# A change to a kernel

A Trainium2 kernel in raw Bass. Each change is traced through the code before it is run; then its result is given, and at the end why.

## The inputs

From the reference program:

~~~python
D_MODEL = 1024
BATCH = 1
SEQ = 256
DEPTH = 2
N_A = DEPTH // 2
PLE_DIM = 256
NORM_EPS = 1e-6
L2_EPS = 1e-6
GDN_QK_HEADS = 8
GDN_V_HEADS = 16
GDN_HEAD_DIM = 128
GDN_CONV = 4
GDN_CHUNK = 64
GDN_QK_W = GDN_QK_HEADS * GDN_HEAD_DIM
GDN_V_W = GDN_V_HEADS * GDN_HEAD_DIM
GDN_CONV_W = 2 * GDN_QK_W + GDN_V_W
GDN_IN_W = GDN_CONV_W + GDN_V_W + 2 * GDN_V_HEADS
NSA_HEADS = 16
NSA_GROUPS = 4
NSA_HEAD_DIM = 64
NSA_REP = NSA_HEADS // NSA_GROUPS
CMP_BLOCK = 32
CMP_STRIDE = 16
CMP_HIDDEN = 256
SEL_BLOCK = 64
SEL_TOPK = 16
WINDOW = 512
Q_BLOCK = 128
FORCED_SCORE = 1e4
NSA_Q_W = NSA_HEADS * NSA_HEAD_DIM
NSA_QG_W = NSA_Q_W + 3 * NSA_HEADS
NSA_KV_W = 6 * NSA_GROUPS * NSA_HEAD_DIM
FFN_HIDDEN = ((8 * D_MODEL + 3 * 256 - 1) // (3 * 256)) * 256
kernel_name = "yoco_gdn_nsa_hybrid"
_drawn_inputs = setup_inputs
def setup_inputs(seed: int = 0) -> dict:
    key = jax.random.key(seed)
    ks = jax.random.split(key, 24)
    f32 = jnp.float32
    n_b = DEPTH - N_A
    def nrm(k, shape, fan_in):
        return jax.random.normal(k, shape, f32) * (fan_in ** -0.5)
    def gain(k, shape):
        return 1.0 + 0.05 * jax.random.normal(k, shape, f32)
    dt = jnp.exp(jax.random.uniform(ks[10], (N_A, GDN_V_HEADS), f32, math.log(1e-3), math.log(1e-1)))
    return {
        "x": jax.random.normal(ks[0], (BATCH, SEQ, D_MODEL), f32),
        "p": jax.random.normal(ks[1], (DEPTH, BATCH, SEQ, PLE_DIM), f32),
        "mix_pre_norm": gain(ks[2], (DEPTH, D_MODEL)),
        "mix_post_norm": gain(ks[3], (DEPTH, D_MODEL)),
        "ffn_pre_norm": gain(ks[4], (DEPTH, D_MODEL)),
        "ffn_post_norm": gain(ks[5], (DEPTH, D_MODEL)),
        "gdn_w_in": nrm(ks[6], (N_A, D_MODEL, GDN_IN_W), D_MODEL),
        "gdn_conv_w": nrm(ks[7], (N_A, GDN_CONV, GDN_CONV_W), GDN_CONV),
        "gdn_a_log": jnp.log(jax.random.uniform(ks[8], (N_A, GDN_V_HEADS), f32, 1.0, 16.0)),
        "gdn_dt_bias": dt + jnp.log(-jnp.expm1(-dt)),
        "gdn_o_norm": gain(ks[9], (N_A, GDN_HEAD_DIM)),
        "gdn_w_out": nrm(ks[11], (N_A, GDN_V_W, D_MODEL), GDN_V_W),
        "kv_norm": gain(ks[12], (D_MODEL,)),
        "kv_w": nrm(ks[13], (D_MODEL, NSA_KV_W), D_MODEL),
        "cmp_pos": 0.1 * jax.random.normal(ks[14], (2, CMP_BLOCK, NSA_HEAD_DIM), f32),
        "cmp_w1": nrm(ks[15], (2, CMP_BLOCK * NSA_HEAD_DIM, CMP_HIDDEN), CMP_BLOCK * NSA_HEAD_DIM),
        "cmp_w2": nrm(ks[16], (2, CMP_HIDDEN, NSA_HEAD_DIM), CMP_HIDDEN),
        "nsa_w_qg": nrm(ks[17], (n_b, D_MODEL, NSA_QG_W), D_MODEL),
        "nsa_w_o": nrm(ks[18], (n_b, NSA_Q_W, D_MODEL), NSA_Q_W),
        "ffn_w_in": nrm(ks[19], (DEPTH, D_MODEL, 2 * FFN_HIDDEN), D_MODEL),
        "ffn_w_out": nrm(ks[20], (DEPTH, FFN_HIDDEN, D_MODEL), FFN_HIDDEN),
        "ple_w_in": nrm(ks[21], (DEPTH, PLE_DIM, D_MODEL), PLE_DIM),
        "ple_w_gate": nrm(ks[22], (DEPTH, D_MODEL, D_MODEL), D_MODEL),
    }
def setup_inputs(seed=0):
    import zlib
    import numpy as np
    out = dict(_drawn_inputs(seed))
    spreads = {}
    factors = {}
    for name, (base, spread) in spreads.items():
        noise = np.random.default_rng([zlib.crc32(name.encode()), seed]).standard_normal(out[name].shape)
        drawn = base * np.exp(spread * noise) if base else spread * noise
        out[name] = __import__('jax').numpy.asarray(drawn.astype(out[name].dtype))
    for name, factor in factors.items():
        out[name] = (out[name] * factor).astype(out[name].dtype)
    return out
~~~

## The kernel

This version passes the check below. Parts that the changes do not touch are left out, as marked.

~~~python
from contextlib import ExitStack
import concourse.bass as bass
from concourse import mybir
P = 128
T = 256
TT = T // P
DM = 1024
KD = DM // P
HK, HV, HD = 8, 16, 128
CONVW = (2 * HK + HV) * HD
FFN = 2816
KF = FFN // P
# ... lines 13 to 23 left out
LV = 7
# ... lines 25 to 54 left out
def build(nc, x, p, mix_pre_norm, mix_post_norm, ffn_pre_norm, ffn_post_norm, gdn_w_in, gdn_conv_w, gdn_a_log,
          gdn_dt_bias, gdn_o_norm, gdn_w_out, kv_norm, kv_w, cmp_pos, cmp_w1, cmp_w2, nsa_w_qg, nsa_w_o,
          ffn_w_in, ffn_w_out, ple_w_in, ple_w_gate, out):
    with ExitStack() as ctx:
# ... lines 59 to 96 left out
        masks = sb("level_masks", [P, LV, P])
# ... lines 98 to 114 left out
        gdn = sb("gdn", [P, 12800])
# ... lines 116 to 145 left out
        dE = ar(2, 4, P)
        dQ = ar(2, 4, P)
        dA = ar(2, 4, P)
# ... lines 149 to 189 left out
        def bank(b, *shape):
            n = 1
            for v in shape:
                n *= v
            v = ps[:, b, 0:n]
            names = "abcd"[:len(shape)]
            return v.rearrange(f"p ({' '.join(names)}) -> p {' '.join(names)}", **dict(zip(names, shape))) \
                if len(shape) > 1 else v
# ... lines 198 to 206 left out
        S = {}
        for name in ("wt_act wt_dve hi_done lo_done hi_first lo_first unit_done x_in x_in1 w_first vec0_in vec_in small_in gain_in "
# ... lines 209 to 212 left out
                     "gtri_done kq_ps dA_ps dA_ex dQ_ps dQ_ex qs_ps qs_sb a_sb qk_sb kt_ps ktok_sb vt_ps bv_sb w_init "
                     "y_ps y_sb t_ps t_sb ap_sb wp_sb zq_hi zq_lo hi_half wq_hi mk_dve p0_act mx0_dve z_ps w_upd u_ps vn_sb fv_sb s_ps s_sb ks_ps r1_sb o_ps o_sb o_sq on_dve on_root on_rec ot_sb "
# ... lines 215 to 232 left out
        def cargs(v):
            return (ACT.Copy,) if v == 0 else ()
# ... lines 235 to 348 left out
        def _(pool):
# ... lines 350 to 380 left out
            for v in range(1, LV):
# ... lines 382 to 399 left out
        def _(pe):
            mm = nc.tensor.matmul
            def transpose(o, i):
                return nc.tensor.transpose(o, i, ident[:, :])
# ... lines 404 to 502 left out
                    last = mm(bank(b, TT, P)[:, a, :], rcol[:, a:a + 1].to_broadcast([P, P]), ident[:, :], start=True,
                              stop=True)
                last.then_inc(S["rb_ps"], 1)
            def head_sums(u):
                pe.wait_ge(S["l2_sq"], u + 1)
                for tile in range(2):
                    n = 2 * u + tile
                    last = mm(ps[0:16, 0, 0:T], selt[:, 15 - n:31 - n], scr[:, n, :], start=n == 0, stop=n == 15,
                              skip_group_check=True)
                if u == 7:
                    last.then_inc(S["sum_ps"], 1)
            for k in range(KD):
                pe.wait_ge(S["xlo_done"], k + 1)
                if k == 0:
                    pe.wait_ge(S["lo_first"], 1)
                if k == 4:
                    pe.wait_ge(S["lo_done"], 1)
                for tile in range(2):
                    last = unit_products(0, QKV_BANKS[0], x_hi, x_lo, tile, k, k == 0 and tile == 0, k == KD - 1)
            last.then_inc(S["unit_done"], 1)
            pe.wait_ge(S["vec_in"], 16 * 7)
            transpose(bank(5, 4, P)[:, 0, :], rows)
            transpose(bank(5, 4, P)[:, 1, :], crows).then_inc(S["vec_ps"], 1)
            for u in range(1, 2 * PAIRS["qkv"]):
                if u >= 4:
                    pe.wait_ge(S["conv_done"], u - 3)
                stage_unit("qkv", u % 2, x_hi, x_lo, u // 2, QKV_BANKS[u % 4])
                if 2 <= u < 10:
                    head_sums(u - 2)
                if u == 5:
                    pe.wait_ge(S["wt_dve"], 2)
                    logit_rows(0, 2 * HV, 6, x_hi, x_lo)
                if u == 7:
                    pe.wait_ge(S["vec_sb"], 2)
                    logit_cols(2 * HV, 5, 1, S["ba_ps"])
                if u == 11:
                    pe.wait_ge(S["sum_sb"], 1)
                    for a in range(TT):
                        last = nc.tensor.transpose(bank(4, TT, 16)[:, a, :], tkr[0:16, token(a)], ident[0:16, 0:16])
                    last.then_inc(S["sumt_ps"], 1)
            pe.wait_ge(S["ba_dve"], N_DECAY)
            pe.wait_ge(S["cst_pool"], N_CST)
            gflat = gdec.rearrange("p a h -> p (a h)")
            mm(bank(6, 2, 32)[:, 0, :], tri_le[:, :], gflat, start=True, stop=True)
            mm(bank(6, 2, 32)[:, 1, :], tri_gt[:, :], gflat, start=True, stop=True).then_inc(S["cum_ps"], 1)
            def decay_rows(j, c):
                pe.wait_ge(S["gtri_done"], 2 * j + c + 1)
                if c == 0 and j >= 2:
                    pe.wait_ge(S["olo_done"], 2 * j - 2)
                o = bank((0, 4)[c], 4, P)
                mm(o, causb[:, :], over(identb[:, :], 1, 4), start=True, stop=False, skip_group_check=True)
                mm(o, tri_gr[:, :], gtri[:, 0, c], start=False, stop=False, skip_group_check=True)
                mm(o, tri_gr[:, :], gtri[:, 1, c], start=False, stop=True, skip_group_check=True).then_inc(S["dA_ps"], 1)
            def delta(j):
                def keys(c):
                    if c == 0:
                        pe.wait_ge(S["silu_done"], (10, 13, 14, 16)[j])
                    if j == 0:
                        pe.wait_ge(S["conv_done"], 15)
                    elif c == 1:
                        pe.wait_ge(S["qs_sb"], j)
                    for i in range(2):
                        k_, q_ = qkvT[:, HK + 2 * j + i, token(c)], qkvT[:, 2 * j + i, token(c)]
                        mm(bank(2 + c, 4, P)[:, i, :], k_, k_, start=True, stop=True)
# ... lines 567 to 577 stand in the diff
                        pe.wait_ge(S["zs_sb"], 2 * j)
                    else:
                        pe.wait_ge(S["conv_done"], 16)
                        pe.wait_ge(S["cum_act"], 2)
                    for n in range(4):
                        last = transpose(bank(6 + c, 4, P)[:, n, :], qkvT[:, 2 * HK + 4 * j + n, token(c)])
                    last.then_inc(S["vt_ps"], 1)
                def a_turned(c):
                    pe.wait_ge(S["dA_ex"], 2 * j + 2)
                    pe.wait_ge(S["a_sb"], 2 * j + c + 1)
                    for n in range(4):
                        last = transpose(bank((4, 0)[c], 4, P)[:, n, :], dA[:, c, n, :])
                    last.then_inc(S["y_ps"], 1)
                def y_products(v, c):
                    pe.wait_ge(S["w_upd"], 14 * j + 2 * (v - 1) + c + 1)
                    pe.wait_ge(S["ap_sb"], 6 * j + v)
                    for n in range(2):
                        a_ = Ap[:, v % 2, 4 * c + 2 * n:4 * c + 2 * n + 2, :].rearrange("p h b -> p (h b)")
                        last = mm(bank((4, 0)[c], 2, P)[:, n, :], a_, odd(W[:, c, 2 * n:2 * n + 2, :], 1 << v), start=True,
                                  stop=True)
                    last.then_inc(S["y_ps"], 1)
# ... lines 599 to 604 stand in the diff
                    last.then_inc(S["t_ps"], 1)
                def z_products(v, c):
                    pe.wait_ge(S["y_sb"], 14 * j + 2 * v + c + 1)
                    pe.wait_ge(S["t_sb"], 12 * j + 2 * (v - 1) + c + 1)
                    if v == 1:
                        pe.wait_ge(S["qk_sb"], 2 * j + c + 1)
                    for n in range(2):
                        last = mm(bank(2 + c, 2, P)[:, n, :], TTp[:, c, n, :], yb[:, c, n, :], start=True, stop=True)
                    last.then_inc(S["z_ps"], 1)
                def z_part(part):
                    q, kk = divmod(part, 4)
                    if kk < 3:
                        pe.wait_ge(S["zq_lo"], 3 * (2 * j + q) + kk + 1)
                    else:
                        pe.wait_ge(S["lo_done"], U0["z"] + 2 * j + q + 1)
                    for a in range(TT):
                        if part == 0:
                            pe.wait_ge(S["bv_sb"], 2 * j + 1 + a)
                        last = token_products(q, 4, 6 + a, x_tok, a, kk, 4 * q, q == 0, q == 1)
                    if kk == 3:
                        last.then_inc(S["unit_done"], 1)
                if j == 0:
                    decay_rows(0, 0)
                    decay_rows(0, 1)
                decay_cols(0)
                keys(0)
                decay_cols(1)
                keys(1)
                values_turned(0)
                a_turned(0)
                pe.wait_ge(S["dQ_ex"], 2 * j + 1)
                for c in range(2):
                    for i in range(2):
                        last = transpose(bank(5, 2, 2, P)[:, c, i, :], qkvT[:, HK + 2 * j + i, token(c)])
                last.then_inc(S["kt_ps"], 1)
                a_turned(1)
                values_turned(1)
                for v in range(1, LV):
                    y_products(v, 0)
                    if v > 1:
                        z_products(v - 1, 1)
                    turned(v, 0)
                    z_part(v - 1)
                    z_products(v, 0)
                    y_products(v, 1)
                    turned(v, 1)
                z_part(6)
                z_products(LV - 1, 1)
                pe.wait_ge(S["w_upd"], 14 * j + 13)
                for n in range(4):
                    last = mm(bank(4, 4, P)[:, n, :], W[:, 0, n, :], bv[:, 0, n, :], start=True, stop=True)
                last.then_inc(S["u_ps"], 1)
                if j:
                    o_turned(j - 1, (5, 0))
                pe.wait_ge(S["fv_sb"], j + 1)
                for n in range(4):
                    last = mm(bank(2, 4, P)[:, n, :], ktok[:, 0, n // 2, :], bv[:, 0, n, :], start=True, stop=True)
                last.then_inc(S["s_ps"], 1)
                z_part(7)
                pe.wait_ge(S["vn_sb"], 2 * j + 1)
                pe.wait_ge(S["s_sb"], j + 1)
                for n in range(4):
                    last = mm(bank(4, 4, P)[:, n, :], qkvT[:, HK + 2 * j + n // 2, P:T], Ss[:, n, :], start=True, stop=True)
                last.then_inc(S["ks_ps"], 1)
                for n in range(4):
                    last = mm(bank(1, 4, P)[:, n, :], dQ[:, 0, n, :], vn[:, 0, n, :], start=True, stop=True)
                last.then_inc(S["o_ps"], 1)
                if j < 3:
                    decay_rows(j + 1, 0)
# ... lines 674 to 685 left out
                pe.wait_ge(S["o_sb"], 2 * j + 1)
# ... lines 687 to 930 left out
        def _(act):
# ... lines 932 to 936 left out
            def split(stage, q, i=0):
# ... lines 938 to 945 left out
                elif stage.startswith("gate") and q == 0 and isinstance(i, int) and i == 0:
                    act.wait_ge(S["unit_done"], U0[stage] - 2)
                elif not isinstance(u, int) or u >= 2:
                    act.wait_ge(S["unit_done"], u - 1)
                c0 = DM * q if stage.startswith("pin") else 0
                A(whi[:, place(stage, q), c0:c0 + n], ring_raw(u) if stage == "qkv" else raw[:, q, 0:n],
                  ACT.Copy).then_inc(S["hi_done"], 1)
            def split_halves(stage, q):
                act.wait_ge(landed[q], 16 * U0[stage] + 16 + 16 * q - RING_OFF)
                act.wait_ge(S["unit_done"], U0[stage] + q - 1)
                for part, done in ((slice(0, 2 * NW), "hi_half"), (slice(2 * NW, 4 * NW), "hi_done")):
                    A(whi[:, place(stage, q), part], raw[:, q, part], ACT.Copy).then_inc(S[done], 1)
# ... lines 958 to 966 left out
            def x_item(n, dst, src, scale=None):
                if n >= 2:
                    act.wait_ge(S["xlo_done"], n - 1)
                if scale is None:
                    A(dst, src, ACT.Copy).then_inc(S["xhi_done"], 1)
                else:
                    A(dst, src, ACT.Copy, scale=scale).then_inc(S["xhi_done"], 1)
# ... lines 974 to 1005 left out
            table(ACT.Sqrt)
            for a in range(TT):
                act.wait_ge(S["x_in" if a == 0 else "x_in1"], 16)
                A(junk[:, a], h[:, a, :], ACT.Square, accum_out=ssq[:, 2, a:a + 1]).then_inc(S["h_sq"], 1)
            act.wait_ge(S["h_sq"], 2)
            A(rcol[:, :], ssq[:, 2, :], ACT.Sqrt, bias=epsc[:, 0:1], scale=1.0 / DM).then_inc(S["pre_root"], 1)
            act.wait_ge(S["rcol_done"], 1)
            A(xn[:, 0, :], h[:, 0, :], ACT.Copy, scale=rcol[:, 0:1]).then_inc(S["xn_act"], 1)
            act.wait_ge(S["mixg_sb"], 1)
            for k in range(KD):
                act.wait_ge(S["xt_ps"], k + 1)
                A(xhi[:, k, :], bank((k + 1) % 8, T), ACT.Copy, scale=mixg[:, k:k + 1]).then_inc(S["xhi_done"], 1)
                if k == 1:
                    act.wait_ge(S["w_first"], 16)
                    A(whi[:, 0, 0:4 * UW], raw[:, 0, 0:4 * UW], ACT.Copy).then_inc(S["hi_first"], 1)
                if k == 3:
                    act.wait_ge(landed[0], 16)
                    A(whi[:, 0, 4 * UW:], raw[:, 0, 4 * UW:], ACT.Copy).then_inc(S["hi_done"], 1)
            split("qkv", 1)
            table(ACT.Silu)
            def taps(u):
                act.wait_ge(S["unit_done"], u + 1)
                if u >= 4:
                    act.wait_ge(S["silu_done"], u - 3)
                else:
                    act.wait_ge(S["vec_sb"], 2)
                for n in range(2):
                    A(acc[:, u % 4, n, :], bank(QKV_BANKS[u % 4], 2, T)[:, n, :], ACT.Copy,
                      scale=cw[:, 3, 2 * u + n:2 * u + n + 1]).then_inc(S["tap_done"], 1)
            def silu_qkv(u):
                act.wait_ge(S["conv_done"], u + 1)
                A(qkvT[:, 2 * u:2 * u + 2, :], acc[:, u % 4], ACT.Silu).then_inc(S["silu_done"], 1)
                if u < HK:
                    act.wait_ge(S["silu_done"], u + 1)
                    A(scr[:, 2 * u:2 * u + 2, :], qkvT[:, 2 * u:2 * u + 2, :], ACT.Square).then_inc(S["l2_sq"], 1)
            for u in range(14):
                split("qkv", u % 2, (u + 2) // 2)
                taps(u)
                if u:
                    silu_qkv(u - 1)
                if u == 3:
                    act.wait_ge(S["small_in"], 16 * 9)
                    A(wtok[:, 0, :, 0:2 * HV], wba, ACT.Copy).then_inc(S["wt_act"], 1)
                    A(wtok[:, 0, :, 2 * HV:], wgt, ACT.Copy).then_inc(S["wt_act"], 1)
                if u == 11:
                    act.wait_ge(S["ba_dve"], 4)
                    A(sm[2], sm[2], ACT.Exp, scale=-1.0).then_inc(S["ba_act"], 1)
                    A(alog[:, :], alog[:, :], ACT.Exp).then_inc(S["ba_act"], 1)
                    A(sm[6], balog[:, :, 0:HV], ACT.Exp, scale=-1.0).then_inc(S["ba_act"], 1)
                    table(ACT.Silu)
            act.wait_ge(S["l2_dve"], 3)
            A(kr, kk, ACT.Sqrt).then_inc(S["l2_root"], 1)
            table(ACT.Exp)
            def quarter(u, part):
                q = u % 2
                if part == 0:
                    act.wait_ge(landed[q], 16 * (u - q) + 16 + 16 * q - RING_OFF)
                    act.wait_ge(S["unit_done"], u - 1)
                c4 = slice(part * 512, (part + 1) * 512)
                A(whi[:, q, c4], raw[:, q, c4], ACT.Copy).then_inc(S["hi_done" if part == 3 else "zq_hi"], 1)
            def z_quarter(m):
                if m < 32:
                    quarter(U0["z"] + m // 4, m % 4)
            taps(14)
# ... lines 1070 to 1075 stand in the diff
            def delta(j):
                def turned(v, c):
                    act.wait_ge(S["t_ps"], 12 * j + 2 * (v - 1) + c + 1)
                    A(TTp[:, c], bank((5, 1)[c], 2, P), ACT.Copy).then_inc(S["t_sb"], 1)
                def w_packed(v, c):
                    act.wait_ge(S["w_upd"], 14 * j + 2 * (v - 1) + c + 1)
                    act.wait_ge(S["w_init"], 2 * j + c + 1)
                    A(Wp[:, c].rearrange("p n (h i) -> p (n h) i", i=64).rearrange("p h (m b) -> p h m b", b=1 << v),
                      even(W[:, c], 1 << v), ACT.Copy).then_inc(S["wp_sb"], 1)
                def a_packed(v):
                    if v == 1:
                        act.wait_ge(S["a_sb"], 2 * j + 2)
                    else:
                        act.wait_ge(S["y_ps"], 14 * j + 2 * v - 2)
                    A(Ap[:, v % 2].rearrange("p h (m b) -> p h m b", b=1 << v),
                      even(dA.rearrange("p c h i -> p (c h) i"), 1 << v), ACT.Copy).then_inc(S["ap_sb"], 1)
                if j:
                    act.wait_ge(S["u_ps"], 2 * j)
                for c in range(2):
                    A(even(W[:, c], 1), even(over(ident[:, :], 1, 4), 1), ACT.Copy).then_inc(S["w_init"], 1)
                if j == 0:
                    decay_a(0, 0)
# ... lines 1098 to 1106 stand in the diff
                for v in range(1, LV):
                    w_packed(v, 0)
# ... lines 1109 to 1120 stand in the diff
                if j:
                    o_split_hi_part(j - 1, (5, 0))
                act.wait_ge(S["s_ps"], j + 1)
                A(Ss, bank(2, 4, P), ACT.Copy).then_inc(S["s_sb"], 1)
                if j < 3:
                    silu_qkv(13 + j)
                else:
                    table(ACT.Silu)
                act.wait_ge(S["unit_done"], U0["z"] + 2 * j + 2)
                for a in range(TT):
                    A(zs[:, a], bank(6 + a, 4, P), ACT.Silu).then_inc(S["zs_sb"], 1)
# ... lines 1132 to 1148 stand in the diff
                A(dE[:, c], bank((0, 4)[c], 4, P), ACT.Exp).then_inc(S["dA_ex"], 1)
            def o_first(j):
                act.wait_ge(S["o_ps"], 2 * j + 1)
                if j:
                    act.wait_ge(S["ot_ps"], 2 * j)
                A(osb[:, 0], bank(1, 4, P), ACT.Copy).then_inc(S["o_sb"], 1)
            def q_state(j):
                act.wait_ge(S["qs_ps"], j + 1)
                for n in range(4):
                    last = A(osb[:, 1, n, :], bank(3, 4, P)[:, n, :], ACT.Copy, scale=einc[:, 1, 4 * j + n:4 * j + n + 1])
                last.then_inc(S["qs_sb"], 1)
            def o_squares(c, j):
                act.wait_ge(S["o_sb"], 2 * j + c + 1)
                if j or c:
                    act.wait_ge(S["o_sq"], 2 * j + c)
                for n in range(4):
                    last = A(osq[:, n, :], osb[:, c, n, :], ACT.Square, accum_out=ost[:, 0, c, n:n + 1])
                last.then_inc(S["o_sq"], 1)
            def o_split_hi_part(j, banks):
                for half in range(2):
                    act.wait_ge(S["ot_ps"], 2 * j + half + 1)
                    A(osplit[:, 2 * HK + 4 * j + 2 * half:2 * HK + 4 * j + 2 * half + 2, :], bank(banks[half], 2, T), ACT.Copy,
                      scale=vecs[:, ONORM:ONORM + 1]).then_inc(S["ohi_done"], 1)
            for j in range(4):
                delta(j)
            act.wait_ge(S["on_dve"], 4)
            A(ost[:, 1], ost[:, 1], ACT.Sqrt).then_inc(S["on_root"], 1)
            def o_split_hi(u):
                if u == 2:
                    o_split_hi_part(3, (4, 5))
            def ffn_and_ple(layer):
                blocks, x0, hb, n = 11 * layer, (8, 44)[layer], 12 * layer, 1 + 2 * layer
                fin_, fout_, pin_, gate_ = (f"{v}{layer}" for v in ("fin", "fout", "pin", "gate"))
                def x_part(a, ks):
                    for k in ks:
                        act.wait_ge(S["ht_ps"], 1 + 6 * layer + a)
                        x_item(x0 + (k // 4) * 8 + a * 4 + k % 4, xhi[:, k, a * P:(a + 1) * P],
                               bank(4 + 2 * a + k % 2, 4, P)[:, k // 2, :], gain(FFNPRE[layer], k))
                def silu_part(i, par, a):
                    if a == 0:
                        act.wait_ge(S["fin_ps"], i + (blocks + 1))
                    else:
                        act.wait_ge(S["unit_done"], i * 2 + (U0[fin_] + 2))
                    A(sil[:, par, a, :], bank(2 * par + a, 2, T)[:, 0, :], ACT.Silu,
                      scale=rcol[:, a:a + 1]).then_inc(S["sg_done"], 1)
                def hidden_hi(i, par):
                    act.wait_ge(S["tr_ps"], i + (blocks + 1))
                    A(big[:, bass.ds(i * 2, 2), :], bank(4 + par, 2, T), ACT.Copy).then_inc(S["fhi_done"], 1)
                def block_(i, par, previous):
                    if previous:
                        split(fin_, 0, i + 1)
                        hidden_hi(i - 1, 1 - par)
                    silu_part(i, par, 0)
                    silu_part(i, par, 1)
                    split(fin_, 1, i + 1)
                x_part(0, range(4))
                split_halves(fin_, 1)
                x_part(1, range(4))
                x_part(0, range(4, 8))
                x_part(1, range(4, 8))
                split(fin_, 0, 1)
                pre_norm(2 + 2 * layer, lambda a: hb + 2 * a + 2)
                table(ACT.Silu)
# ... lines 1212 to 1216 left out
                def extra(u):
                    if u == 2:
                        hidden_hi(10, 0)
                    if u == 3:
                        act.wait_ge(S["pt_ps"], layer + 1)
                        A(phl[:, 0:2, :], bank(6, 2, T), ACT.Copy).then_inc(S["phi_done"], 1)
# ... lines 1223 to 1263 left out
            A(vtk[:, 0], bank(2, 2, T), ACT.Copy, scale=rcol[:, 0:1]).then_inc(S["v_sb"], 1)
            split("kv", 1, 1)
            A(vtk[:, 1], bank(3, 2, T), ACT.Copy, scale=rcol[:, 1:2]).then_inc(S["v_sb"], 1)
            act.wait_ge(S["rb_ps"], 1)
            A(rpre[:, :], bank(1, T), ACT.Copy).then_inc(S["rpre_done"], 1)
            A(rq, bank(1, T), ACT.Copy, scale=ND ** -0.5).then_inc(S["rpre_done"], 1)
# ... lines 1270 to 1278 left out
            A(hpre[0:61, :], ps[0:61, 4, 0:256], ACT.Copy).then_inc(S["hb_sb"], 1)
# ... lines 1280 to 1291 left out
            def cmp_copy(hf, b):
                act.wait_ge(S["pct_ps"], hf + 1)
                A(pct[0:60, 2 * hf:2 * hf + 2, :], ps[0:60, b, 0:512].rearrange("p (a b) -> p a b", a=2),
                  ACT.Copy).then_inc(S["pct_sb"], 1)
# ... lines 1296 to 1310 left out
            def turned(p, e):
                if p >= 2:
                    act.wait_ge(S["av_ps"], p - 1)
                for b in range(2):
                    act.wait_ge(S["ptr_ps"], 4 * p + 2 * e + b + 1)
                    A(pts[:, p % 2, e, b], bank(6 + b, 3, P), ACT.Copy).then_inc(S["pts_act"], 1)
            def out_hi(p):
                act.wait_ge(S["av_ps"], p + 1)
                A(big[:, p, :], bank(p % 2, T), ACT.Copy).then_inc(S["ahi"], 1)
            def wo_quarter(m):
# ... lines 1321 to 1325 left out
                A(whi[:, place("wo", u), c4], raw[:, u, c4], ACT.Copy).then_inc(S["hi_done" if part == 3 else "wq_hi"], 1)
# ... lines 1327 to 1351 left out
        def _(dve):
# ... lines 1353 to 1459 left out
                ba(stt(out=sm[1], in0=sm[5], scalar=2.0, in1=sm[1], op0=ALU.mult, op1=ALU.add))
                done()
                ba(stt(out=gdec, in0=sm[1], scalar=-1.0, in1=over(alog[:, :], 1, TT), op0=ALU.mult, op1=ALU.mult))
                done()
                ba(V.tensor_copy(ghl[:, 0], gdec))
                done()
                ba(V.tensor_tensor(ghl[:, 1], gdec, ghl[:, 0], ALU.subtract))
                assert n_ba[0] == N_DECAY, n_ba[0]
                done()
            def beta_columns():
                dve.wait_ge(S["l2_root"], 1)
                ba(V.tensor_scalar(sm[6], sm[6], 1.0, None, ALU.add))
                ba(V.reciprocal(kr, kr))
                ba(V.reciprocal(krr, kk))
                done()
                ba(V.reciprocal(beta, sm[6]))
                done()
                b3 = beta.rearrange("p a (h r) -> p a h r", r=2)
                ba(V.tensor_tensor(acol.rearrange("p a (h r) -> p a h r", r=2), b3, over(krr, 3, 2), ALU.mult))
                ba(V.tensor_tensor(bcol.rearrange("p a (h r) -> p a h r", r=2), b3, over(kr, 3, 2), ALU.mult))
                assert n_ba[0] == N_BA, n_ba[0]
                done()
            def triangles(j, c):
                for part in range(2):
                    last = V.tensor_tensor(gtri[:, part, c], over(ghl[:, part, c, 4 * j:4 * j + 4], 2, P),
                                           over(tri_le[:, :], 1, 4), ALU.mult)
                last.then_inc(S["gtri_done"], 1)
            for u in range(15):
                if u == 10:
                    dve.wait_ge(S["sum_ps"], 1)
                    V.tensor_copy(tkr[0:16, :], ps[0:16, 0, 0:T]).then_inc(S["sum_sb"], 1)
                if u == 12:
                    decay_columns()
                if u < 14:
                    split("qkv", u % 2, (u + 2) // 2)
                if u == 14:
                    dve.wait_ge(S["cst_pool"], N_CST)
                    V.tensor_copy(tri_gr[:, :], tri_gt[:, :])
                    triangles(0, 0)
                    triangles(0, 1)
                conv(u)
                if u == 4:
                    for n, (cols, w) in enumerate(((slice(0, 2 * HV), wba), (slice(2 * HV, 80), wgt))):
                        dve.wait_ge(S["wt_act"], n + 1)
                        V.tensor_tensor(wtok[:, 1, :, cols], w, wtok[:, 0, :, cols], ALU.subtract).then_inc(S["wt_dve"], 1)
                if u == 6:
                    logit_copy(2 * HV, 6, 1)
                if u == 8:
                    decay_inputs()
                if u == 12:
                    head_columns()
            beta_columns()
            conv(15)
            def quarter(u, part):
                q = u % 2
                if part == 3:
                    dve.wait_ge(S["hi_done"], u + 1)
                else:
                    dve.wait_ge(S["zq_hi"], 3 * (u - U0["z"]) + part + 1)
                c4 = slice(part * 512, (part + 1) * 512)
                V.tensor_tensor(wlo[:, q, c4], raw[:, q, c4], whi[:, q, c4],
                                ALU.subtract).then_inc(S["lo_done" if part == 3 else "zq_lo"], 1)
            def z_quarter(m):
# ... lines 1523 to 1528 stand in the diff
                def keys_decayed(c):
                    dve.wait_ge(S["kq_ps"], 2 * j + c + 1)
                    dve.wait_ge(S["dQ_ex"], 2 * j + c + 1)
                    for n in range(4):
                        last = stt(out=dA[:, c, n, :], in0=bank(2 + c, 4, P)[:, n // 2, :],
                                   scalar=acol[:, c, 4 * j + n:4 * j + n + 1], in1=dA[:, c, n, :], op0=ALU.mult, op1=ALU.mult)
                    last.then_inc(S["a_sb"], 1)
                def scores_decayed(c):
                    V.tensor_tensor(dQ[:, c].rearrange("p (k r) s -> p k r s", r=2), over(bank(2 + c, 4, P)[:, 2:4, :], 2, 2),
                                    dE[:, c].rearrange("p (k r) s -> p k r s", r=2), ALU.mult).then_inc(S["qk_sb"], 1)
                def y_out(v, c):
                    dve.wait_ge(S["y_ps"], 14 * j + 2 * v + c + 1)
                    V.tensor_tensor(yb[:, c], bank((4, 0)[c], 2, P), over(masks[:, v, :], 1, 2), ALU.mult).then_inc(S["y_sb"], 1)
                def first_level(c):
                    dve.wait_ge(S["y_ps"], 14 * j + c + 1)
                    y0 = yb[:, c].rearrange("p n s -> p (n s)").rearrange("p (h m) -> p h m", h=4)
                    at = bank((4, 0)[c], 4, 64, 2)
                    V.tensor_tensor(y0, at[:, :, :, 1], over(below0[:, :], 1, 4), ALU.mult).then_inc(S["y_sb"], 1)
                    dve.wait_ge(S["w_init"], 2 * j + c + 1)
                    dve.wait_ge(S["y_sb"], 14 * j + c + 1)
                    w = W[:, c].rearrange("p h (m e) -> p h m e", e=2)[:, :, :, 1]
                    eye = over(ident[:, :], 1, 4).rearrange("p h (m e) -> p h m e", e=2)[:, :, :, 1]
                    V.tensor_tensor(w, eye, y0, ALU.subtract).then_inc(S["w_upd"], 1)
                def update(v, c):
                    b = 1 << v
                    dve.wait_ge(S["z_ps"], 12 * j + 2 * (v - 1) + c + 1)
                    w = odd(W[:, c], b)
                    V.tensor_tensor(w, w, bank(2 + c, 4, 64 // b, b), ALU.subtract).then_inc(S["w_upd"], 1)
                def values_scaled(c):
                    dve.wait_ge(S["vt_ps"], 2 * j + c + 1)
# ... lines 1559 to 1579 stand in the diff
                        o_scaled(j - 1, v - 5, (2, 3))
                    update(v, 0)
                    y_out(v, 1)
                    if v in (4, 5) and j:
                        o_scaled(j - 1, v - 4, (0, 1))
                if j == 3:
                    quarter(U0["gout"], 0)
                update(LV - 1, 1)
                dve.wait_ge(S["u_ps"], 2 * j + 1)
                if j == 0:
# ... lines 1590 to 1596 stand in the diff
                    quarter(U0["gout"], 1)
                    quarter(U0["gout"], 2)
                dve.wait_ge(S["ks_ps"], j + 1)
                dve.wait_ge(S["bv_sb"], 2 * j + 2)
                if j == 0:
                    dve.wait_ge(S["cum_dve"], 1)
                for n in range(4):
                    last = stt(out=bv[:, 1, n, :], in0=bank(4, 4, P)[:, n, :], scalar=nbe[:, 1, 4 * j + n:4 * j + n + 1],
                               in1=bv[:, 1, n, :], op0=ALU.mult, op1=ALU.add)
                last.then_inc(S["r1_sb"], 1)
                if j == 3:
                    quarter(U0["gout"], 3)
                dve.wait_ge(S["u_ps"], 2 * j + 2)
                V.tensor_copy(vn[:, 1], bank(2, 4, P)).then_inc(S["vn_sb"], 1)
                if j < 3:
                    z_quarter(8 * j + 8)
# ... lines 1613 to 1618 stand in the diff
                    last = stt(out=ost[:, 1, a, :].rearrange("p (k r) -> p k r", r=2),
                               in0=ost[:, 0, a, :].rearrange("p (k r) -> p k r", r=2), scalar=1.0 / HD,
                               in1=over(cq[:, a, 2 * j:2 * j + 2], 2, 2), op0=ALU.mult, op1=ALU.add)
                last.then_inc(S["on_dve"], 1)
            def o_scaled(j, c, heads):
                if (c, heads[0]) == (0, 0):
                    dve.wait_ge(S["on_root"], j + 1)
                    V.reciprocal(ost[:, 2], ost[:, 1]).then_inc(S["on_rec"], 1)
                    dve.wait_ge(S["on_rec"], j + 1)
                    dve.wait_ge(S["zs_sb"], 2 * j + 2)
                for n in heads:
                    last = stt(out=osb[:, c, n, :], in0=osb[:, c, n, :], scalar=ost[:, 2, c, n:n + 1], in1=zs[:, c, n, :],
                               op0=ALU.mult, op1=ALU.mult)
                if heads[-1] == 3:
                    last.then_inc(S["ot_sb"], 1)
            def o_split_lo_part(j, banks):
                for half in range(2):
                    dve.wait_ge(S["ohi_done"], 2 * j + half + 1)
                    lo, hi = o_low(4 * j + 2 * half), 2 * HK + 4 * j + 2 * half
                    stt(out=osplit[:, lo:lo + 2, :], in0=bank(banks[half], 2, T), scalar=vecs[:, ONORM:ONORM + 1],
                        in1=osplit[:, hi:hi + 2, :], op0=ALU.mult, op1=ALU.subtract).then_inc(S["olo_done"], 1)
            for j in range(4):
                delta(j)
            split("gout", 1)
            o_root(3)
            for c in range(TT):
                o_scaled(3, c, range(4))
            def o_split_lo(u):
                if u == 2:
                    o_split_lo_part(3, (4, 5))
            def res_out(n, banks, c, a):
                dve.wait_ge(S["sq_ready"], 4 * n + 2 * c + a + 1)
                V.tensor_tensor(y[:, a, c * NW:(c + 1) * NW], bank(banks[c][a], NW), pgain[:, n % 2, c * NW:(c + 1) * NW],
                                ALU.mult).then_inc(S["res_sb"], 1)
            def post(n, name, banks, following, ready, extra=None, x_part=None):
                per = PAIRS[name]
                for u in range(2, 2 * per):
                    if u == per + 1:
                        dve.wait_ge(S["gain_in"], 32 if n < 2 else 64)
                        res_out(n, banks, 0, 0)
                    split(name, u % 2, u // 2)
                    if u == per + 1:
                        res_out(n, banks, 0, 1)
                        V.tensor_scalar(wbias[:, :], ssq[:, 0, :], 1.0 / DM, EPS, ALU.mult, ALU.add).then_inc(S["ss_b"], 1)
                    if extra:
                        extra(u)
                if x_part:
                    split_half(following, 0, 0)
                    split_half(following, 0, 1)
                else:
                    split(following, 0)
                    split(following, 1)
                for a in range(TT):
                    res_out(n, banks, 1, a)
                    if x_part and a:
                        x_part(0, (0, 1))
                    dve.wait_ge(S["root_done"], 2 * n + a + 1)
                    V.reciprocal(rpost[:, a:a + 1], rpost[:, a:a + 1]).then_inc(S["rpost_done"], 1)
                    dve.wait_ge(S["rpost_done"], 2 * n + a + 1)
                    dve.wait_ge(S["res_sb"], 4 * n + 2 + a + 1)
                    for hh in range(2):
                        part = slice(hh * NW, (hh + 1) * NW)
                        stt(out=h[:, a, part], in0=y[:, a, part], scalar=rpost[:, a:a + 1], in1=h[:, a, part], op0=ALU.mult,
# ... lines 1682 to 1935 left out
~~~

## The check

Each version is built for the chip and then run in the instruction-level simulator with its race detector on. The run must end, and the outputs must be finite and agree with the reference within bounds. A version can fail by a data race, a semaphore race, a deadlock, NaN or inf, wrong values, a read of memory that it has not written, or a refusal by the build. The simulator fills memory that was never written with NaN and refuses most reads of bytes that still belong to an earlier tile. The race detector takes semaphore waits and drains, with what follows from them, as order. Queue order serves between TensorE's matmuls and transposes, except in the row-tile case below; on another engine it does not order a compute instruction's write after an earlier compute instruction's read, whatever the distance. It also counts as data races, when nothing orders them, two engines on one PSUM bank and 32-partition quadrant, reads included; two matmuls from different row tiles of one tiling mode into one bank and quadrant; and two Pool instructions in which different Q7 cores both read or both write the same 16 partitions, the cores being counted from each operand's start partition. A wait on an engine's compute instruction covers its earlier compute instructions. Most reads of SBUF or PSUM bytes last written under another tensor's name are refused, padding included.

## Change 1, to the kernel above

~~~diff
--- before.py
+++ after.py
@@ -567,11 +567,9 @@
                         last = mm(bank(2 + c, 4, P)[:, 2 + i, :], k_, q_, start=True, stop=True)
                     last.then_inc(S["kq_ps"], 1)
                 def decay_cols(c):
-                    if c == 1 and j:
-                        pe.wait_ge(S["o_sb"], 2 * j)
                     pe.wait_ge(S["dA_ex"], 2 * j + c + 1)
                     for n in range(4):
-                        last = transpose(bank((5, 1)[c], 4, P)[:, n, :], dE[:, c, n, :])
+                        last = transpose(bank((5, 0)[c], 4, P)[:, n, :], dE[:, c, n, :])
                     last.then_inc(S["dQ_ps"], 1)
                 def values_turned(c):
                     if j:
@@ -599,6 +597,8 @@
                 def turned(v, c):
                     if (v, c) == (1, 0):
                         pe.wait_ge(S["ktok_sb"], j + 1)
+                    elif v == 1 and j:
+                        pe.wait_ge(S["o_sb"], 2 * j)
                     pe.wait_ge(S["wp_sb"], 12 * j + 2 * (v - 1) + c + 1)
                     for n in range(2):
                         last = transpose(bank((5, 1)[c], 2, P)[:, n, :], Wp[:, c, n, :])
@@ -1070,6 +1070,7 @@
             z_quarter(0)
             z_quarter(1)
             taps(15)
+            z_quarter(2)
             act.wait_ge(S["cum_ps"], 1)
             A(einc, bank(6, 2, TT, HV)[:, 0], ACT.Exp).then_inc(S["cum_act"], 1)
             A(faft, bank(6, 2, TT, HV)[:, 1], ACT.Exp).then_inc(S["cum_act"], 1)
@@ -1098,9 +1099,7 @@
                     decay_a(0, 1)
                 for c in range(2):
                     act.wait_ge(S["dQ_ps"], 2 * j + c + 1)
-                    A(dA[:, c], bank((5, 1)[c], 4, P), ACT.Copy).then_inc(S["dQ_ex"], 1)
-                if j:
-                    o_squares(1, j - 1)
+                    A(dA[:, c], bank((5, 0)[c], 4, P), ACT.Copy).then_inc(S["dQ_ex"], 1)
                 act.wait_ge(S["kt_ps"], j + 1)
                 A(ktok, bank(5, 2, 2, P), ACT.Copy).then_inc(S["ktok_sb"], 1)
                 a_packed(1)
@@ -1109,12 +1108,14 @@
                     turned(v, 0)
                     if v < LV - 1:
                         a_packed(v + 1)
-                    z_quarter(8 * j + v + 1)
+                    z_quarter(8 * j + v + 2)
                     w_packed(v, 1)
-                    if v == 1 and j:
+                    if v == 3 and j:
                         act.wait_ge(S["on_dve"], j)
                         A(ost[:, 1], ost[:, 1], ACT.Sqrt).then_inc(S["on_root"], 1)
                     turned(v, 1)
+                    if v < 3 and j:
+                        o_squares(v - 1, j - 1)
                 if j == 3:
                     for part in range(4):
                         quarter(U0["gout"], part)
@@ -1132,17 +1133,17 @@
                 if j < 3:
                     table(ACT.Exp)
                 o_first(j)
-                z_quarter(8 * j + 8)
                 if j < 3:
                     decay_a(j + 1, 0)
-                z_quarter(8 * j + 9)
-                o_squares(0, j)
-                if j == 3:
+                else:
+                    o_squares(0, j)
                     split("gout", 1)
                 q_state(j)
                 if j < 3:
                     decay_a(j + 1, 1)
-                if j == 3:
+                    z_quarter(8 * j + 9)
+                    z_quarter(8 * j + 10)
+                else:
                     o_squares(1, j)
             def decay_a(j, c):
                 act.wait_ge(S["dA_ps"], 2 * j + c + 1)
@@ -1523,6 +1524,7 @@
                 if m < 32:
                     quarter(U0["z"] + m // 4, m % 4)
             z_quarter(0)
+            z_quarter(1)
             dve.wait_ge(S["cum_act"], 2)
             stt(out=nbe, in0=acol, scalar=-1.0, in1=einc, op0=ALU.mult, op1=ALU.mult).then_inc(S["cum_dve"], 1)
             def delta(j):
@@ -1559,21 +1561,23 @@
                     V.tensor_tensor(bv[:, c], bank(6 + c, 4, P), over(bcol[:, c, 4 * j:4 * j + 4], 2, P),
                                     ALU.mult).then_inc(S["bv_sb"], 1)
                 keys_decayed(0)
-                scores_decayed(0)
                 keys_decayed(1)
                 first_level(0)
                 values_scaled(0)
+                values_scaled(1)
+                y_out(1, 0)
+                scores_decayed(0)
                 first_level(1)
+                update(1, 0)
+                y_out(1, 1)
                 scores_decayed(1)
-                if j:
-                    o_root(j - 1)
-                for v in range(1, LV):
+                z_quarter(8 * j + 2)
+                for v in range(2, LV):
+                    if v == 3 and j:
+                        o_root(j - 1)
                     y_out(v, 0)
-                    if v == 1:
-                        values_scaled(1)
-                    else:
-                        update(v - 1, 1)
-                    z_quarter(8 * j + v)
+                    update(v - 1, 1)
+                    z_quarter(8 * j + v + 1)
                     if v in (3, 4) and j < 3:
                         triangles(j + 1, v - 3)
                     if v >= 5 and j:
@@ -1590,7 +1594,6 @@
                     dve.wait_ge(S["cum_act"], 2)
                 V.tensor_tensor(bv[:, 0], bank(4, 4, P), over(faft[:, 0, 4 * j:4 * j + 4], 2, P), ALU.mult).then_inc(S["fv_sb"], 1)
                 V.tensor_copy(vn[:, 0], bank(4, 4, P)).then_inc(S["vn_sb"], 1)
-                z_quarter(8 * j + 7)
                 if j:
                     o_split_lo_part(j - 1, (5, 0))
                 if j == 3:
@@ -1613,6 +1616,8 @@
                 dve.wait_ge(S["qs_sb"], j + 1)
                 dve.wait_ge(S["o_ps"], 2 * j + 2)
                 V.tensor_tensor(osb[:, 1], osb[:, 1], bank(1, 4, P), ALU.add).then_inc(S["o_sb"], 1)
+                if j < 3:
+                    z_quarter(8 * j + 9)
             def o_root(j):
                 dve.wait_ge(S["o_sq"], 2 * j + 2)
                 for a in range(TT):
~~~

### Trace

1. The hunks in order.
- PE `decay_cols`: the `o_sb` wait is gone, and the c=1 transposes go to bank 0 instead of bank 1.
- PE `turned`: (1,1) with j>0 now waits `o_sb` 2j. It writes bank 1.
- ACT: `z_quarter(2)` is added before the `cum_ps` wait.
- ACT `delta`: the `dA` copy for c=1 reads bank 0, and the early `o_squares(1, j-1)` is removed.
- ACT level loop: z quarters shift by one, the Sqrt moves to v=3, and `o_squares(v-1, j-1)` runs at v=1 and 2.
- ACT tail: z quarters, `o_squares` and `split("gout", 1)` are rearranged.
- DVE: `z_quarter(1)` is added up front.
- DVE `delta`: level 1 is unrolled, with `y_out(1, 0)` and `scores_decayed(0)` placed before `first_level(1)`. `o_root` moves to v=3.
- DVE: `z_quarter(8*j+7)` is dropped after `vn`, and `z_quarter(8*j+9)` is added at the tail.

2. Bank 0 for `decay_cols(1)`. Who touched it before? `decay_rows(j, 0)` wrote it, and ACT `decay_a(j, 0)` read it, giving `dA_ex` 2j+1. The transposes wait `dA_ex` 2j+2, so that read is done.
The next writer is `a_turned(1)`, also in bank 0. It waits `a_sb` 2j+2, which comes from `keys_decayed(1)`, which waited `dQ_ex` 2j+2, the ACT copy out of bank 0. The chain holds.

3. Bank 1. The last user in trip j-1 is the DVE add into `osb[:, 1]`, which increments `o_sb` to 2j. The first writer in trip j is now `turned(1, 1)`, with `pe.wait_ge(S["o_sb"], 2 * j)`. For j=1 that is `o_sb` 2. Nothing else in the printed trip writes bank 1 sooner.

4. z quarters, counted.
- ACT does 0, 1, 2 up front, then 8j+3..8j+8 in levels v=1..6, then 8j+9 and 8j+10 for j<3. Trip 0 gives 3..10, trip 1 gives 11..18, trip 2 gives 19..26. Trip 3 gives 27..31, with 32 cut by `if m < 32`.
- DVE does 0, 1, then 8j+2, 8j+3..8j+7, 8j+8 and 8j+9. Trip 0 gives 2..9, and trip 3 gives 26..31.
Both sequences are complete and in order, so the `zq_hi` and `zq_lo` counts keep their meaning.
Could ACT stall at v=6 on m=8j+8? `quarter` part 0 waits `unit_done` u-1 = U0+2j+1, which `z_part(3)` gives at v=4. PE reaches that without it.

5. Progress of the new DVE order at j=0. `values_scaled(1)` needs `vt_ps` 2, from `values_turned(1)`, which follows `a_turned(1)`. That needs `a_sb` 2, already given. `y_out(1, 0)` needs `y_ps` 3. The increments are `a_turned(0)`=1, `a_turned(1)`=2, `y_products(1, 0)`=3. The last waits `w_upd` 1 (`first_level(0)`) and `ap_sb` 1. `a_packed(1)` waits only `a_sb` 2. No cycle forms here.
`z_part(0)` wants `bv_sb` 1 and 2, both issued by then.

6. `yb[:, 0]` is rewritten by `y_out(1, 0)` after `first_level(0)` read it on the same engine. Is that write ordered after the read? `y_ps` 3 follows `w_upd` 1, which is the completion of the reading subtract. The wait inside `y_out` carries it.

7. The `y_sb` count, since the order of its increments has changed. Old order: `first_level(0)`=14j+1, `first_level(1)`=14j+2, `y_out(1, 0)`=14j+3. New order at j=0:
- `first_level(0)`: 1
- `y_out(1, 0)`: 2
- `first_level(1)`, the `y0` multiply: 3
- `y_out(1, 1)`: 4

Readers: `z_products(1, 0)` waits 14j+2+0+1 = 3, and `z_products(1, 1)` waits 4. Both still cover their `yb`, merely later for c=0.
But `first_level(c)` itself holds `dve.wait_ge(S["y_sb"], 14 * j + c + 1)` between the multiply writing `y0` and the subtract reading it. For c=1, j=0 the threshold is 2.

8. Does that wait still cover the multiply? `y_sb` became 2 at `y_out(1, 0)`, earlier in the DVE queue. The c=1 multiply brings it to 3. A wait for 2 therefore passes without the multiply having finished.
The other wait between them, `dve.wait_ge(S["w_init"], 2 * j + c + 1)`, concerns ACT copies into `W`, which do not depend on the multiply.
The subtract `V.tensor_tensor(w, eye, y0, ALU.subtract)` then reads `yb[:, 1]` right behind the instruction that writes it, with no wait on that writer and no drain between.

9. Can queue order on DVE stand in? The Trainium skill's VectorE page says the pipeline flush does not make a same-engine read-after-write safe: with no semaphore between two consecutive operations, stale tails were measured. The check gives queue order only to TensorE and takes waits and drains as order. Nothing else closes the pair.
The same holds for every j: the threshold is 14j+2 and the count after `y_out(1, 0)` is 14j+2.

10. Is it rather a semaphore race? All `y_sb` increments come from DVE in one fixed order, and the wait is met by the `y_out` increment on every schedule. The fault is the unordered bytes of `yb[:, 1]`.

11. Remaining places.
- `z_products(1, c)` overwrites bank 2+c after `qk_sb` 2j+c+1. `scores_decayed(0)` precedes `update(1, 0)`, and `scores_decayed(1)` precedes level 2, so PE is not blocked.
- `w_upd` order is unchanged: `first_level(0)`, `first_level(1)`, `update(1, 0)`, then `update(1, 1)` at v=2.
- `o_root(j-1)` at v=3 waits `o_sq` 2j. ACT issues `o_squares(1, j-1)` after `turned(2, 1)`, whose PE side needs `update(1, 1)`, done by DVE at v=2. It closes.
- The Sqrt at v=3 waits `on_dve` j, and `o_scaled` starts at v=4 with `on_root`.
- `dQ[:, 0]` is rewritten after DVE's earlier wait on `o_ps` 2j, so the old PE reads are over.

12. Weighing. The banks, z counts and progress hold on the printed lines. The one fault is certain and is met in the first trip: the wait in `first_level(1)` is already satisfied by `y_out(1, 0)`, leaving the write and read of `yb[:, 1]` on VectorE unordered. No earlier stall hides it. The forecast is a data race reported at j=0.

Verdict before the run: it fails with a data race (chance of passing: 4 in 100).

### Result

The version failed with a data race.

~~~text
RaceCondition: Single-core race (core 0)
READ(gdn) without proper synchronization with prior op WRITE(gdn) which is DVE instruction #195, but this READ is only synchronized with DVE instructions through #193.
Prior Instruction I-7430 : DVE TensorTensor wait:S[y_ps]>=2 out=[dt.float32@gdn_set+5376:[[12800, 128], [1, 256]]] in=[dt.float32@ps_set+1:[[4096, 128], [2, 256]], dt.float32@below_even_set:[[64, 128], [0, 4], [1, 64]]] op=AluOpType.mult  update:S[y_sb]++1
Current Instruction I-7433 : DVE TensorTensor wait:S[y_sb]>=2 out=[dt.float32@gdn_set+3585:[[12800, 128], [2, 256]]] in=[dt.float32@ident_set+1:[[128, 128], [0, 4], [2, 64]], dt.float32@gdn_set+5376:[[12800, 128], [1, 256]]] op=AluOpType.subtract  update:S[w_upd]++1
~~~

## Trying a fix

Steps 7 to 9 found it. I-7430, DVE #195 waiting `y_ps` 2, is the j=0, c=1 multiply; I-7433 is its subtract, whose `y_sb` 2 reaches only #193, `y_out(1, 0)`. The wait must count 14j+3 for c=1 and stay at 14j+1 for c=0.

~~~diff
--- before.py
+++ after.py
@@ -1548,5 +1548,5 @@
                     V.tensor_tensor(y0, at[:, :, :, 1], over(below0[:, :], 1, 4), ALU.mult).then_inc(S["y_sb"], 1)
                     dve.wait_ge(S["w_init"], 2 * j + c + 1)
-                    dve.wait_ge(S["y_sb"], 14 * j + c + 1)
+                    dve.wait_ge(S["y_sb"], 14 * j + 2 * c + 1)
                     w = W[:, c].rearrange("p h (m e) -> p h m e", e=2)[:, :, :, 1]
                     eye = over(ident[:, :], 1, 4).rearrange("p h (m e) -> p h m e", e=2)[:, :, :, 1]
~~~

The c=1 subtract now waits for its own multiply, the third `y_sb` increment of each trip. That multiply is ahead of it in the same queue and needs only `y_ps` 14j+2, so no deadlock follows. `z_products(1, 0)` already waits for 14j+3, and no count changes. The remaining risk is a second fault in the moved `o_squares`, bank 0 or z quarters, which the early stop hid; their printed waits appear to close. Chance of passing: 85 in 100.

The patched version passed the check.

The run confirms that waiting for the c=1 multiply's own increment closes the race, and shows no second fault; the patched version was not run on a chip. It cures the fault and takes back no part of the change. One place is left: `z_products(1, 0)` still waits for 14j+3, though `y_out(1, 0)` now gives 14j+2, so PE waits there for the c=1 multiply as well.

## Why change 1 failed

The deciding rule is in the check: VectorE queue order does not order this read after the write. Before the change both `first_level` calls came before any `y_out`, and that order alone made the unchanged threshold name the c=1 multiply. The Trainium skill's VectorE page agrees on same-engine reads, so a chip may be exposed too; it measured other access shapes, and whether this pair reads stale data on a chip was not measured.

The trace in hindsight. Steps 7 and 8 decided it, by recounting the `y_sb` increments against the threshold for c=1, and they hold. Step 9 supplied the rule, and the message confirms the pair and the first trip.

The failing run stops at the race, so it does not itself confirm the bank, quarter and progress arguments of steps 2 to 6 and 11. The patched version, which keeps those lines, fits them in the simulator. The trace named no second fault, and the run of the patched version showed none.

To carry over. When a change reorders instructions that increment one counting semaphore, recount every wait on it, including a same-engine wait between a write and its read, because an unchanged threshold may now be met by a different instruction.
